# A change to a kernel

A Trainium2 kernel in raw Bass. Each change is traced through the code before it is run; then its result is given, and at the end why.

## The inputs

From the reference program:

~~~python
D_MODEL = 2048
BATCH = 1
SEQ = 256
DEPTH = 1
CONV_CH = 1024
CONV_K = 31
N_HEADS = 8
QK_NOPE = 128
QK_ROPE = 64
V_HEAD = 128
QK_HEAD = QK_NOPE + QK_ROPE
Q_LORA = 768
KV_LORA = 512
ATTN_CH = N_HEADS * V_HEAD
MIX_WIDTH = CONV_CH + ATTN_CH
IN_COLS = 2 * CONV_CH + Q_LORA + KV_LORA + QK_ROPE
ROPE_THETA = 10000.0
Q_BLOCK = 128
D_FF = ((8 * D_MODEL // 3 + 255) // 256) * 256
EPS = 1e-6
POOL_WIDTH = D_MODEL // 2
POOL_WINDOWS = (2, 4, 8, 16)
POOL_GROUP = POOL_WIDTH // len(POOL_WINDOWS)
LRU_WIDTH = D_MODEL // 2
LRU_HEADS = 8
LRU_HEAD_DIM = LRU_WIDTH // LRU_HEADS
CONV_WIDTH = 4
LRU_C = 8.0
MIX_WIDTH_2 = POOL_WIDTH + LRU_WIDTH
IN_PROJ_WIDTH = POOL_WIDTH + 2 * LRU_WIDTH
PEER_HEADS = 8
PEER_N_KEYS = 128
PEER_N_EXPERTS = PEER_N_KEYS * PEER_N_KEYS
PEER_D_KEY = 256
PEER_HALF = PEER_D_KEY // 2
PEER_TOPK = 16
PEER_CHUNK = 128
_drawn_inputs = setup_inputs
def setup_inputs(seed=0):
    out = dict(first_inputs(seed))
    for name, value in second_inputs(seed + 1).items():
        if name != "x":
            out[name + "_2"] = value
    return out
def setup_inputs(seed=0):
    import zlib
    import numpy as np
    out = dict(_drawn_inputs(seed))
    spreads = {}
    factors = {'conv_ln_b': 3.154,
     'norm1_g_2': 3.928,
     'pool_b_2': 7.617,
     'pool_scale_2': 18.987,
     'conv_b_2': 12.506,
     'gate_a_b_2': 64.0,
     'gate_x_b_2': 50.406,
     'norm2_g_2': 30.272,
     'norm_f_g_2': 7.851}
    for name, (base, spread) in spreads.items():
        noise = np.random.default_rng([zlib.crc32(name.encode()), seed]).standard_normal(out[name].shape)
        drawn = base * np.exp(spread * noise) if base else spread * noise
        out[name] = __import__('jax').numpy.asarray(drawn.astype(out[name].dtype))
    for name, factor in factors.items():
        out[name] = (out[name] * factor).astype(out[name].dtype)
    return out
~~~

## The kernel

This version passes the check below. Parts that the changes do not touch are left out, as marked.

~~~python
from contextlib import ExitStack
import numpy as np
import concourse.bass as bass
from concourse import mybir
ALU = mybir.AluOpType
ACT = mybir.ActivationFunctionType
AX = mybir.AxisListType
F32 = mybir.dt.float32
F32R = mybir.dt.float32r
I32 = mybir.dt.int32
U32 = mybir.dt.uint32
P = 128
S = 256
TT = S // P
D = 2048
DT = D // P
CONV_CH = 1024
CT = CONV_CH // P
CONV_K = 31
HEADS = 8
NOPE, ROPE, VH = 128, 64, 128
QK = NOPE + ROPE
QLT = 768 // P
KVT = 512 // P
DFF = 5632
FT = DFF // P
EPS = 1e-6
ROPE_THETA = 10000.0
SCALE = float(QK) ** -0.5
MASKED = -1e30
POOL_WINDOWS = (2, 4, 8, 16)
WMAX = max(POOL_WINDOWS)
LRU_C = 8.0
LCONV = 4
PH = 8
NKEY = 128
TOPK = 16
HSLOTS = TT * TOPK
# ... lines 39 to 45 stand in the diff
    for i in range(len(blocks) + LAG):
        for k in range(TOPK):
            if i < len(blocks):
                order.append(("u", *blocks[i], k))
            if i >= LAG:
                order.append(("v", *blocks[i - LAG], k))
    return order
def row_user(table, t, n, k):
    if table == "u":
        return "dot"
    return "sum" if t == TT - 1 and n >= PH - LAG and k % 2 == 0 else "add"
ROW_ORDER = row_order()
ROW_AT = {what: j for j, what in enumerate(ROW_ORDER)}
ROWS_ALL = 17
ROWS_AT = {0: range(2), 2: range(2, 4), 8: range(4, 6), 20: range(6, 7), 24: range(7, 9), 31: range(9, 11), 37: range(11, 13),
           43: range(13, ROWS_ALL)}
ROWS_FREE = {2: 1, 8: 2, 20: 4, 24: 5, 31: 6, 37: 7, 43: PH}
def row_buffers():
    before, uses, count, plan = {}, {}, {}, []
    ring, base = [], 0
    for j, what in enumerate(ROW_ORDER):
        if j in ROWS_AT:
            turn = (j - base) % len(ring) if ring else 0
            ring, base = [*ROWS_AT[j], *ring[turn:], *ring[:turn]], j
        b = ring[(j - base) % len(ring)]
# ... lines 71 to 74 left out
        before[b] = (user, count[user])
    return plan
ROW_PLAN = row_buffers()
RING = 4
UNIT = 2048
KU = 8
# ... lines 81 to 83 left out
def unit_plan():
# ... lines 85 to 91 left out
    for name, n, split in seq:
        unit[name], piece[name], plain[name] = len(free), n_piece, n_plain
        for _ in range(n):
            loads.append({"uq": 4}.get(name, 1) + (loads[-RING] if len(loads) >= RING else 0))
# ... lines 96 to 111 left out
PARAM_TILES = (
    (("pre_mix_norm", 16), ("q_norm", 6), ("kv_norm", 4), ("conv_b", 8), ("conv_ln_g", 8), ("conv_ln_b", 8),
# ... lines 114 to 119 left out
def param_columns():
    at, col = {}, 0
    for tile in PARAM_TILES:
        for name, rows in tile:
            at[name] = col
            col += rows
    return at, col
def build(nc, A, out):
    PC, NPARAM = param_columns()
    with ExitStack() as ctx:
# ... lines 130 to 134 left out
        for name, words in (("raw", RING * UNIT), ("whi", 4 * 1024), ("wlo", 4 * 1024), ("xhi", DT * S), ("xlo", DT * S),
                            ("res", DT * S), ("tmp", DT * S), ("mix", DT * S), ("arena", 10240), ("rest", 4736), ("spare", 960)):
# ... lines 137 to 140 left out
        raw = sb("raw", "raw", 0, [P, RING, UNIT])
        whi = sb("whi", "whi", 0, [P, 4, KU, P], F32R)
        wlo = sb("wlo", "wlo", 0, [P, 4, KU, P], F32R)
        x_split = sb("x_split", "xhi", 0, [P, DT, 2, S], F32R)
        xhi, xlo = x_split[:, :, 0, :], x_split[:, :, 1, :]
        res = sb("res", "res", 0, [P, DT, S])
        tmp = sb("tmp", "tmp", 0, [P, DT, S])
        mix = sb("mix", "mix", 0, [P, DT, S])
# ... lines 149 to 174 left out
        conv_a = sb("conv_a", "arena", 0, [P, CT, S])
        conv_u = sb("conv_u", "arena", 2048, [P, CT, CPAD + S])
        q_lat = sb("q_lat", "arena", 4336, [P, QLT, S])
        kv_lat = sb("kv_lat", "arena", 5872, [P, KVT, S])
        k_raw = sb("k_raw", "arena", 6896, [P, S])
        sig = sb("sig", "arena", 7152, [P, 2, 2, S])
        sq_ln = sb("sq_ln", "arena", 2048, [P, CT, S])
        rot = sb("rot", "arena", 7152, [P, HEADS // 2, S])
        mean_b = sb("mean_b", "arena", 8176, [P, S])
        angle = sb("angle", "arena", 8432, [P, S])
        cosT = sb("cosT", "arena", 8688, [P, S])
        sinT = sb("sinT", "arena", 8944, [P, S])
        k_pe = sb("k_pe", "arena", 9200, [P, S])
        q_nope = sb("q_nope", "wlo", 2048, [P, HEADS, S])
        q_pe = sb("q_pe", "whi", 3072, [P, HEADS // 2, S])
        k_nope = sb("k_nope", "xlo", 0, [P, HEADS, S])
        v_tok = sb("v_tok", "xlo", 2048, [P, TT, HEADS * VH])
        h_split = sb("h_split", "arena", 0, [P, HCH, 2, S], F32R)
        hhi, hlo = h_split[:, :, 0, :], h_split[:, :, 1, :]
        silu = sb("silu", "arena", 2 * HCH * S, [P, 2, S])
        hid = sb("hid", "arena", 2 * HCH * S + 2 * S, [P, 2, S])
        LPAD = LCONV - 1
        p_u = sb("p_u", "arena", 0, [P, 8, WMAX + S])
        l_x = sb("l_x", "arena", 2176, [P, 8, LPAD + S])
        l_i = sb("l_i", "arena", 2176, [P, 8, S])
        l_gelu = sb("l_gelu", "arena", 4248, [P, 8, S])
        l_xc = sb("l_xc", "arena", 6296, [P, 8, S])
        win = sb("win", "arena", 8344, [P, WMAX + S])
        win2 = sb("win2", "arena", 8616, [P, WMAX + S])
        edge = sb("edge", "arena", 8888, [P, len(POOL_WINDOWS), WMAX])
        p_d = tmp[:, 0:8, :]
        l_m = tmp[:, 8:16, :]
        l_r = mix[:, 8:16, :]
        acc = sb("acc", "arena", 0, [P, TT, D])
# ... lines 209 to 222 stand in the diff
        work = sb("work", "spare", 0, [P, 2, NKEY])
        cand = sb("cand", "spare", 256, [P, TOPK * TOPK])
        cand2 = sb("cand2", "spare", 512, [P, TOPK * TOPK])
        top_v = sb("top_v", "spare", 768, [P, 2, TOPK])
        top_i = sb("top_i", "spare", 800, [P, 2, TOPK], U32)
        top_f = sb("top_f", "spare", 832, [P, 2, TOPK])
        ctop = sb("ctop", "spare", 864, [P, TOPK])
        cpos = sb("cpos", "spare", 880, [P, TOPK], U32)
        cposi = sb("cposi", "spare", 896, [P, 2, TOPK], I32)
        cposf = sb("cposf", "spare", 928, [P, 2, TOPK])
        pl_all = ctx.enter_context(nc.psum_tensor("pl", [P, 2048], F32))
        pg_all = ctx.enter_context(nc.psum_tensor("pg", [P, 2048], F32))
        pl = [pl_all[:, n * 512:(n + 1) * 512] for n in range(4)]
        pg = [pg_all[:, n * 512:(n + 1) * 512] for n in range(4)]
        def parts(pair):
            v = pl_all[:, pair * 1024:(pair + 1) * 1024].rearrange("p (f h s) -> p f h s", f=2, h=2)
            return v[:, :, 0, :], v[:, :, 1, :]
        z_tok = pg_all
        pnorm = pg[3][:, 0:S]
        x_in = [sem(f"x_in{c}") for c in range(4)]
        x_gain = sem("x_gain")
        x_pairs = sem("x_pairs")
        freq_read = sem("freq_read")
        par_in = sem("par_in")
        pos_in = sem("pos_in")
        slot_full = [sem(f"slot_full{n}") for n in range(RING)]
# ... lines 249 to 296 left out
        z_scaled = sem("z_scaled")
# ... lines 298 to 323 left out
        out2_ready = sem("out2_ready")
        out2_added = sem("out2_added")
# ... lines 326 to 369 left out
        def col(name, t=0, n=1):
            return par[:, PC[name] + t:PC[name] + t + n]
        def conv_tap(k, c):
            return col("conv_w_lo", k * CT + c) if k < 16 else col("conv_w_hi", (k - 16) * CT + c)
        def plain(unit, *shape):
            n = int(np.prod(shape))
            v = raw[:, unit % RING, 0:n]
# ... lines 377 to 385 left out
        def _(sp):
            for c in range(4):
                sp.dma_start(res[:, 4 * c:4 * c + 4, :], A["x"][:, 4 * c:4 * c + 4, :]).then_inc(x_in[c], 16)
            sp.dma_start(par[:], A["par"]).then_inc(par_in, 16)
            def slot_free(unit, i=None, step=0):
                if unit < RING:
                    return
                split, count = FREE[unit - RING]
                s = w_lo if split else plain_used
                if i is None:
                    sp.wait_ge(s, count)
                else:
                    sp.wait_ge(s, i * step + (count - step))
            def split_unit(unit, src, k=KU):
                dst = raw[:, unit % RING, 0:k * CG].rearrange("p (k c) -> p k c", k=k)
                sp.dma_start(dst, src).then_inc(slot_full[unit % RING], 16)
            def block_of(w, k0, k, cols, c=CG):
                return w[0, k0 * P:(k0 + k) * P, cols:cols + c].rearrange("(k p) c -> p k c", p=P)
            def group(unit, w, cols):
                for half in range(2):
                    slot_free(unit + half)
                    split_unit(unit + half, block_of(w, half * KU, KU, cols))
            def groups(unit, n, parts, halves_first=False):
                for m in range(4):
                    j, half = (m % 2, m // 2) if halves_first else (m // 2, m % 2)
                    w, cols, step, k0, k = parts[j]
                    slot_free(unit + m)
                    split_unit(unit + m, block_of(w, k0 + half * k, k, cols), k)
                with sp.Fori(1, n) as i:
                    for j, (w, cols, step, k0, k) in enumerate(parts):
                        for half in range(2):
                            u = unit + 2 * j + half
                            slot_free(u + RING, i, 8)
                            src = w[0, (k0 + half * k) * P:(k0 + (half + 1) * k) * P, bass.ds(i * step + cols, CG)]
                            split_unit(u, src.rearrange("(k p) c -> p k c", p=P), k)
            for u in range(UNIT0["kraw"] + 1):
                slot_free(u)
                sp.dma_start(raw[:, u % RING, :], A["w_in"][u]).then_inc(slot_full[u % RING], 16)
                if u == 3:
                    sp.dma_start(angle[:].bitcast(I32), A["positions"].broadcast_to([P, S])).then_inc(pos_in, 16)
            for n in range(HEADS // 2):
                u = UNIT0["ukv"] + n
                c = 2 * (NOPE + VH)
                slot_free(u)
                sp.dma_start(plain(u, KVT, c), block_of(A["w_ukv"], 0, KVT, n * c, c)).then_inc(slot_full[u % RING], 16)
            for m in range(HEADS):
                u, n, half = UNIT0["uq"] + m, m // 2, m % 2
                slot_free(u)
                w = plain(u, QLT // 2, 2 * QK)
                for a in range(2):
                    for at, c, m in ((a * NOPE, 0, NOPE), (2 * NOPE + a * ROPE, NOPE, ROPE)):
                        src = block_of(A["w_uq"], half * QLT // 2, QLT // 2, (2 * n + a) * QK + c, m)
                        sp.dma_start(w[:, :, at:at + m], src).then_inc(slot_full[u % RING], 16)
            groups(UNIT0["out1"], 4, [(A["w_out"], j * CG, 2 * CG, 0, KU) for j in range(2)], True)
            for j, (t0, n) in enumerate(CHUNKS):
                groups(UNIT0[f"gu{j}"], n // 2, [(A[w], t0 * P, CG, 0, KU) for w in ("w_gate", "w_up")], j == 0)
                groups(UNIT0[f"down{j}"], 4, [(A["w_down"], a * CG, 2 * CG, t0, n // 2) for a in range(2)])
            for m in range(4):
                u = UNIT0["in2a"] + m
                slot_free(u)
                split_unit(u, block_of(A["w_in_2"], m // 2 * KU, KU, IN2_COLS[m % 2]))
            for n in range(2, 8):
                group(UNIT0["in2a"] + 2 * n, A["w_in_2"], IN2_COLS[n])
            for n, w in enumerate(("gate_a_w_2", "gate_x_w_2")):
                u = UNIT0["gates"] + n
                slot_free(u)
                sp.dma_start(plain(u, 8, P), A[w][0].rearrange("h p c -> p h c")).then_inc(slot_full[u % RING], 16)
            for n in range(8, 12):
                if n == 11:
                    u = UNIT0["pool"]
                    slot_free(u)
                    sp.dma_start(plain(u, 4, 2, 2 * P), A["pool_w_2"][0].rearrange("g (k p) c -> p g k c", p=P))\
                        .then_inc(slot_full[u % RING], 16)
                group(in2_unit(n), A["w_in_2"], IN2_COLS[n])
            groups(UNIT0["out2"], 4, [(A["w_out_2"], j * CG, 2 * CG, 0, KU) for j in range(2)])
            sp.wait_ge(lru_y, 8)
# ... lines 462 to 470 stand in the diff
                    sp.wait_ge(wq_used, 3)
                sp.dma_start(wq[m][:].rearrange("p k f c -> p (k f c)"), A["peer_wq_2"][m]).then_inc(wq_in[m], 16)
            sp.wait_ge(z_ready, TT)
            sp.dma_start(gain_d[0:1, :], A["norm_f_g_2"].rearrange("(a n) -> a n", a=1)).then_inc(gain_in, 16)
            for t in range(TT):
                for q in range(4):
                    sp.wait_ge(fin_out, 4 * t + q + 1)
                    sp.dma_start(out[0, t * P:(t + 1) * P, q * 512:(q + 1) * 512], acc[:, t, q * 512:(q + 1) * 512])\
                        .then_inc(stored, 16)
            sp.wait_ge(stored, 4 * 16 * TT)
        @block.gpsimd
        def _(pool):
            steps = [0]
            def link(ins):
                steps[0] += 1
                ins.then_inc(const_step, 1)
                pool.wait_ge(const_step, steps[0])
            nc.gpsimd.memset(ones[:], 1.0).then_inc(const_ready, 1)
            link(nc.gpsimd.memset(ident[:], 0.0))
            nc.gpsimd.affine_select(out=ident[:], in_=ident[:], compare_op=ALU.not_equal, fill=1.0, base=0,
                                    pattern=[[-1, P]], channel_multiplier=1).then_inc(const_ready, 1)
            HR = ROPE // 2
            link(nc.gpsimd.memset(rotT[:], 0.0))
            for c in range(0, P, HR):
# ... lines 495 to 512 left out
            for m, name in enumerate(ADDED):
                sq = {"post": mix, "postf": mix}.get(name)
# ... lines 515 to 550 left out
        def _(pe):
# ... lines 552 to 562 left out
            def wide_total(name):
# ... lines 564 to 568 left out
                last = sq_r[:, 1] if name == "n2" else mix[:, 14:16, :]
# ... lines 570 to 572 left out
            def squares(name, g):
# ... lines 574 to 577 left out
                mm(pnorm, ones[:], tmp[:, 2 * g, :], start=(g == 0), stop=False)
                last = mm(pnorm, ones[:], tmp[:, 2 * g + 1, :], start=False, stop=(g == 7))
                if g == 7:
                    last.then_inc(norm_sum, 1)
            def half_group(first, half, banks, xs=x_split, k=KU, i=None, step=0, arriving=None, step_of=4, apart=True, between=None):
                for f in range(2):
# ... lines 584 to 587 left out
                    for t in range(k):
                        w, x = whi[:, n % 4, t, :], half * k + t
# ... lines 590 to 599 left out
                    for t in range(k):
                        last = mm(banks[f][:, 0:S], wlo[:, n % 4, t, :], xs[:, half * k + t, 0, :], start=False,
# ... lines 602 to 609 left out
            def two_groups(piece, arriving, name, apart=True):
                for x in range(KU):
                    if x % 2 == 0:
                        pe.wait_ge(x_lo, SPLITS[arriving] + x // 2 + 1)
                    for q in range(4):
# ... lines 615 to 617 left out
                        w = whi[:, n % 4, x, :]
# ... lines 619 to 627 left out
                for q in range(4):
                    n = piece + q
                    pe.wait_ge(w_lo, n + 1)
                    for x in range(KU):
                        last = mm(pl[q][:, 0:S], wlo[:, n % 4, x, :], x_split[:, x, 0, :], start=False, stop=False,
# ... lines 633 to 644 left out
            for t in range(12):
# ... lines 646 to 649 left out
                last = mm(pnorm, ones[:], tmp[:, t if t < 10 else t + 2, :], start=(t == 0), stop=(t == 11))
# ... lines 651 to 657 left out
            norm_total(NI["kv"], tmp[:, 6:10, :])
# ... lines 659 to 661 left out
            pe.wait_ge(slot_full[u % RING], landed(u))
            pe.wait_ge(in1_ready, 14)
            for t in range(DT):
                last = mm(pl[2][:, 0:S], plain(u, DT, 2 * ROPE)[:, t, :], mix[:, t, :], start=(t == 0), stop=(t == DT - 1))
            last.then_inc(plain_used, 1)
            norm_total(NI["q"], tmp)
            def keys_values(n):
                u = UNIT0["ukv"] + n
                pe.wait_ge(slot_full[u % RING], landed(u))
# ... lines 671 to 681 left out
            def head_queries(n, half):
                u = UNIT0["uq"] + 2 * n + half
                pe.wait_ge(slot_full[u % RING], landed(u))
# ... lines 685 to 734 left out
            prob = tmp[:, 8:12, :].rearrange("p a b -> p (a b)")
            probT = tmp[:, 12:16, :].rearrange("p a b -> p (a b)")
# ... lines 737 to 810 left out
            for n in range(2):
                u = UNIT0["gates"] + n
                pe.wait_ge(slot_full[u % RING], landed(u))
# ... lines 814 to 822 left out
            pe.sem_inc(plain_used, 2)
            layer(PIECE0["in2b"], 1, in2_ready, 8, apart=False)
            pe.wait_ge(in2_ready, 11)
            group(PIECE0["in2b"] + 8, PAIRS[0], apart=False)
            u = UNIT0["pool"]
            pe.wait_ge(slot_full[u % RING], landed(u))
            pe.wait_ge(gates_ready, 16)
            w = plain(u, 4, 2, 2 * P)
            for g in range(4):
                pe.wait_ge(pool_d, 2 * (g + 1))
                if g >= 3:
                    pe.wait_ge(pool_y, 2 * (g - 2))
                for f in range(2):
                    for k in range(2):
                        last = mm(pg[g % 3][:, f * S:(f + 1) * S], w[:, g, k, f * P:(f + 1) * P], p_d[:, 2 * g + k, :],
                                  start=(k == 0), stop=(k == 1))
                last.then_inc(pool_done, 1)
            pe.wait_ge(pool_done, 4)
            pe.sem_inc(plain_used, 1)
            pe.wait_ge(in2_ready, 12)
            group(PIECE0["in2b"] + 12, PAIRS[1], apart=False)
            pe.wait_ge(out2_ready, 1)
            half_group(PIECE0["out2"], 0, PAIRS[0], arriving="out2")
            half_group(PIECE0["out2"] + 2, 1, PAIRS[0], arriving="out2")
            pe.wait_ge(out2_ready, 2)
# ... lines 848 to 854 stand in the diff
                    if half == 0 and tokens[0] == 0:
                        pe.wait_ge(wq_ready, n + 1)
                    w = wq[2 * n + half]
                    pe.wait_ge(wq_in[2 * n + half], 32 if n else 16)
                    for t in range(KU):
                        for f in range(2):
                            first = half == 0 and t == 0 and f == 0 and tokens[0] == 0
                            last = mm(bank[:, f * S + cols:f * S + cols + width], w[:, t, f, :],
                                      mix[:, half * KU + t, cols:cols + width], start=first,
                                      stop=(half == 1 and t == KU - 1), skip_group_check=True)
                    if half == 1:
                        last.then_inc(done, 1)
            def peer_scores(n, tokens=range(TT)):
                if n == 0 and tokens[0] == 0:
                    pe.wait_ge(q0_ready, 1)
                else:
                    pe.wait_ge(wq_ready, n + 3)
                if n >= 2:
                    pe.wait_ge(sc_ready, 2 * (n - 1))
                for t in tokens:
                    for half in range(2):
                        m = 2 * t + half
                        last = mm(pl[2 + n % 2][:, m * P:(m + 1) * P], qh[:, n % 2, half, t * P:(t + 1) * P],
                                  keysT[:, half * PH + n, :], start=True, stop=True)
                last.then_inc(sc_done, 1)
            def token_rows(t):
                pe.wait_ge(norm_inv, NI["n2"] + 1)
                for m in range(4 * t, 4 * t + 4):
                    f4 = m % 4
                    if m == 4:
                        pe.wait_ge(rstd_tok, 1)
                    elif m == 5:
                        pe.wait_ge(sc_ready, 1)
                    elif m >= 6:
                        pe.wait_ge(tok_r, m - 1)
                    bank = pg[f4] if t == 0 else pl[3 - m % 2]
                    for f in range(4):
                        last = nc.tensor.transpose(bank[:, f * P:(f + 1) * P],
# ... lines 893 to 898 stand in the diff
            for t in range(TT):
                last = nc.tensor.transpose(pl[3][:, t * P:(t + 1) * P], rstd[:, t * P:(t + 1) * P], ident[:])
            last.then_inc(rstd_T, 1)
            token_rows(0)
            token_rows(1)
            queries(0, tokens=(1,))
            queries(1)
            pe.wait_ge(tok_r, 8)
            peer_scores(0, (1,))
            peer_scores(1)
            for n in range(2, PH):
                queries(n)
                if n > 2:
                    peer_scores(n - 1)
            peer_scores(PH - 1)
            def add_row(t, n, k):
                b, use, at, _ = ROW_PLAN[ROW_AT["v", t, n, k]]
                pe.wait_ge(diag_ready, at)
                pe.wait_ge(row_full[b], 16 * use)
                final = t == 1 and (n, k) == (PH - 1, TOPK - 1)
                before_final = t == 1 and (n, k) == (PH - 1, TOPK - 3)
                for q in (0, 1, 2) if final else (3, 0, 1, 2):
                    last = mm(pl[q], diag[:, (at - 1) % 4, :], row[b][:, q * 512:(q + 1) * 512],
                              start=(t == 1 and n == 0 and k == 0),
                              stop=(final or t == 0 and (n, k) == (PH - 1, TOPK - 1) or before_final and q == 3),
# ... lines 924 to 941 left out
            for n in range(PH):
                if n == PH - LAG + 1:
# ... lines 944 to 948 left out
        def _(act):
            activation = nc.scalar.activation
            def copy(o, i):
                return nc.scalar.activation(o, i, ACT.Copy)
# ... lines 953 to 966 left out
            def weights_hi(unit, piece, k=KU, i=None, step=0, halves=(0, 1), after=None, parts=(0, 1)):
                for half in halves:
                    u = unit + half
                    act.wait_ge(slot_full[u % RING], landed(u) if i is None else i * (2 * step) + landed(u))
                    w = raw[:, u % RING, 0:k * CG].rearrange("p (k f c) -> p k f c", k=k, f=2)
                    for f in parts:
                        n = piece + 2 * half + f
                        if after:
                            act.wait_ge(hi_used, after)
                        elif n >= 4:
                            act.wait_ge(piece_used, n - 3 if i is None else i * step + (n - 3))
                        copy(whi[:, n % 4, 0:k, :], w[:, :, f, :]).then_inc(w_hi, 1)
            def input_hi(ready, gain, unit, piece, after):
                def square(t):
                    activation(tmp[:, t:t + 2, :], res[:, t:t + 2, :], ACT.Square).then_inc(norm_sq, 1)
                for t in range(0, DT, 2):
                    if t >= 12:
                        weights_hi(unit, piece, halves=(0,), after=after, parts=(t // 2 - 6,))
                    act.wait_ge(ready, t // 2 + 1)
                    activation(xhi[:, t, :], res[:, t, :], ACT.Copy, scale=col(gain, t))
                    activation(xhi[:, t + 1, :], res[:, t + 1, :], ACT.Copy, scale=col(gain, t + 1)).then_inc(x_hi, 1)
                    if t < 12:
                        square(t)
                weights_hi(unit, piece, halves=(1,), after=after, parts=(0,))
                square(12)
                square(14)
                weights_hi(unit, piece, halves=(1,), after=after, parts=(1,))
            for c in range(4):
# ... lines 995 to 1000 stand in the diff
                act.wait_ge(norm_out, t + 2)
                copy(xhi[:, t:t + 2, :], mix[:, t:t + 2, :]).then_inc(x_hi, 1)
                if t == 6:
                    weights_hi(UNIT0["in1"], PIECE0["in1"], halves=(0,), parts=(1,))
            weights_hi(UNIT0["in1"], PIECE0["in1"], halves=(1,))
            def in1_out(g):
                act.wait_ge(piece_used, PIECE0["in1"] + 4 * (g + 1))
                a, b = PAIRS[g % 2]
                if g < 8:
                    j = g // 2
                    if g % 2 == 0:
                        dst, fn = conv_a[:, 2 * j:2 * j + 2, :], ACT.Copy
                    else:
                        dst, fn = sig[:, j % 2], ACT.Sigmoid
                        if j >= 2:
                            act.wait_ge(u_ready, j - 1)
                else:
                    j = g - 8
                    dst, fn = (kv_lat[:, 2 * j:2 * j + 2, :] if j < 2 else q_lat[:, 2 * j - 4:2 * j - 2, :]), ACT.Copy
                activation(dst[:, 0, :], a[:, 0:S], fn)
                activation(dst[:, 1, :], b[:, 0:S], fn).then_inc(in1_ready, 1)
            PAIRS = (pl[0:2], pl[2:4])
            for g in range(1, len(IN1_COLS)):
                weights_hi(UNIT0["in1"] + 2 * g, PIECE0["in1"] + 4 * g)
# ... lines 1025 to 1028 left out
                if g == 10:
                    act.wait_ge(in1_ready, 12)
                    norm_squares(NI["kv"], kv_lat, tmp[:, 6:10, :])
                if g == 11:
# ... lines 1033 to 1035 left out
                    activation(cosT[:], cosT[:], ACT.Sin, bias=halfpi[:], scale=-1.0).then_inc(trig_ready, 1)
# ... lines 1037 to 1039 left out
            norm_squares(NI["q"], q_lat, tmp)
# ... lines 1041 to 1058 left out
            score = tmp[:, 0:4, :].rearrange("p a b -> p (a b)")
            prob = tmp[:, 8:12, :].rearrange("p a b -> p (a b)")
            probT = tmp[:, 12:16, :].rearrange("p a b -> p (a b)")
# ... lines 1062 to 1076 left out
            def outputs(hd):
                act.wait_ge(o_done, hd + 1)
                copy(mix[:, 8 + hd, :], pg[1 + hd % 2][:, 0:S]).then_inc(o_ready, 1)
            def conv_out(tiles):
                for c in tiles:
                    activation(mix[:, c, :], conv_a[:, c, :], ACT.Silu, bias=col("conv_ln_b", c)).then_inc(conv_silu, 1)
            def out1_hi(t):
                copy(xhi[:, t:t + 2, :], mix[:, t:t + 2, :]).then_inc(x_hi, 1)
# ... lines 1085 to 1098 left out
            norm_squares(NI["conv"], mix, conv_a)
# ... lines 1100 to 1105 left out
            activation(sq_ln[:, 0:4, :], mix[:, 8:12, :], ACT.Square).then_inc(norm_sq, 1)
# ... lines 1107 to 1125 left out
            activation(sq_ln[:, 4:8, :], mix[:, 12:16, :], ACT.Square).then_inc(norm_sq, 1)
            weights_hi(u + 2, pc + 4, halves=(0,))
            norm_root(NI["attn"])
            for t in range(8, DT, 2):
# ... lines 1130 to 1132 left out
            def gains(a, name, norm, g, i=None):
                done = sq_count(NI[norm], g)
                act.wait_ge(norm_sq, done if i is None else i * 2 + done)
                for f in range(2):
                    t = 2 * g + f
                    if i is None:
                        d, gain = a[:, t, :], col(name, t)
# ... lines 1140 to 1142 left out
                    last = activation(d, d, ACT.Copy, scale=gain)
# ... lines 1144 to 1161 left out
            layer("out1", 4, out1_copied, out1_ready, tmp, mix, lambda: weights_hi(UNIT0["gu0"], PIECE0["gu0"], halves=(0,)))
# ... lines 1163 to 1166 left out
            for c, (t0, n) in enumerate(CHUNKS):
# ... lines 1168 to 1192 left out
                def down_squares(g, i=None):
# ... lines 1194 to 1196 left out
                    activation(two_tiles(mix, g, i), two_tiles(tmp, g, i), ACT.Square).then_inc(norm_sq, 1)
                    gains(tmp, "post_ffn_norm", "postf", g, i)
# ... lines 1199 to 1212 left out
            activation(small[:, 0:8], small[:, 0:8], ACT.Exp, scale=-1.0).then_inc(lam_exp, 1)
# ... lines 1214 to 1223 left out
            for hd in range(8):
# ... lines 1225 to 1227 left out
                activation(l_r[:, hd, :], pg[hd % 3][:, 0:S], ACT.Sigmoid, bias=col("gate_a_b_2", hd)).then_inc(gates_ready, 1)
                activation(l_i[:, hd, :], pg[hd % 3][:, S:2 * S], ACT.Sigmoid, bias=col("gate_x_b_2", hd)).then_inc(gates_ready, 1)
# ... lines 1230 to 1233 left out
            for hd in range(8):
                activation(l_m[:, hd, :], l_r[:, hd, :], ACT.Tanh, scale=small[:, 16 + hd:17 + hd]).then_inc(decay, 1)
            act.wait_ge(decay, 8)
            for hd in range(8):
                activation(l_r[:, hd, :], l_r[:, hd, :], ACT.Exp, scale=small[:, 8 + hd:9 + hd]).then_inc(decay, 1)
# ... lines 1239 to 1247 left out
            for t in range(0, DT, 4):
                act.wait_ge(*((pool_y, t + 4) if t < 8 else (lru_y, t - 4)))
                copy(xhi[:, t:t + 4, :], mix[:, t:t + 4, :]).then_inc(x_hi, 1)
# ... lines 1251 to 1253 left out
            def query_squares(g, i=None):
                act.wait_ge(z_scaled, g + 1 if i is None else i * 2 + (g + 1))
# ... lines 1256 to 1258 left out
                activation(sq_r[:, g % 2], two_tiles(res, g, i), ACT.Square).then_inc(norm_sq, 1)
# ... lines 1260 to 1285 left out
            def gate_exp(t, n):
                act.wait_ge(sel_max, t * PH + n + 1)
                at = t * HROWS + n * TOPK
                g = gate[:, at:at + TOPK]
                activation(g, g, ACT.Exp, scale=small[:, 56 + t:57 + t]).then_inc(sel_exp, 1)
            def gelu_dots(pair):
                act.wait_ge(dot_done, (pair + 1) * 2 * TOPK)
                d = dots[:, pair * 2 * TOPK:(pair + 1) * 2 * TOPK]
                activation(d, d, ACT.Gelu_apprx_tanh).then_inc(act_ready, 1)
            def weight_matrix(t, n, k):
                at = ROW_PLAN[ROW_AT["v", t, n, k]][2]
                if k <= 1:
                    act.wait_ge(weight_ready, t * PH // 2 + n // 2 + 1)
                if at > 4:
                    act.wait_ge(row_added, at - 4)
                c = t * HROWS + n * TOPK + k
                activation(diag[:, (at - 1) % 4, :], ident[:], ACT.Copy, scale=dots[:, c:c + 1]).then_inc(diag_ready, 1)
            def final_root(t):
                act.wait_ge(fin_inv, t + 1)
                activation(small[:, 36 + t:37 + t], small[:, 34 + t:35 + t], ACT.Sqrt).then_inc(fin_rstd, 1)
            query_copy(0, (0,), q0_done, q0_ready)
            score_copy(0, (0,))
            act.wait_ge(rstd_T, 1)
            copy(small[:, 56:56 + TT], pl[3][:, 0:TT * P].rearrange("p (t c) -> p t c", t=TT)[:, :, 0]).then_inc(rstd_tok, 1)
            for m in range(8):
                act.wait_ge(tok_T, m + 1)
                t, f4 = m // 4, m % 4
                copy(acc[:, t, f4 * 512:(f4 + 1) * 512], pg[f4] if t == 0 else pl[3 - m % 2]).then_inc(tok_r, 1)
            query_copy(0, (1,))
            query_copy(1)
            score_copy(0, (1,))
            score_copy(1)
            query_copy(2)
            for n in range(3, PH):
                query_copy(n)
# ... lines 1321 to 1335 stand in the diff
                t, n = divmod(i - LAG, PH)
# ... lines 1337 to 1343 stand in the diff
            for m, q in enumerate((3, 0, 1, 2)):
                act.wait_ge(y_ready, m + 2)
                activation(pl[q], acc[:, 1, q * 512:(q + 1) * 512], ACT.Square, accum_out=small[:, 40 + q:41 + q])\
                    .then_inc(fin_sq, 1)
            final_root(1)
        @block.vector
        def _(dve):
            V = nc.vector
            steps = [0]
            def link(ins):
                steps[0] += 1
                ins.then_inc(dve_step, 1)
                dve.wait_ge(dve_step, steps[0])
            def norm_inverse(n, d):
                dve.wait_ge(norm_sum, n + 1)
                link(V.tensor_scalar(meansq[:], pnorm, 1.0 / d, EPS, ALU.mult, ALU.add))
                if n:
                    dve.wait_ge(norm_rstd, n)
                V.reciprocal(invms[:], meansq[:]).then_inc(norm_inv, 1)
            def norm_scale(n, d):
                norm_inverse(n, d)
                dve.wait_ge(norm_rstd, n + 1)
            def norm_finish(n, src, gain, dst, d):
                norm_scale(n, d)
                for t in range(NORMS[n][1]):
                    V.scalar_tensor_tensor(dst[:, t, :], src[:, t, :], col(gain, t), rstd[:], ALU.mult, ALU.mult)\
                        .then_inc(norm_out, 1)
            def weights_lo(unit, piece, k=KU, i=None, step=0, between=None, halves=(0, 1), early=False, parts=(0, 1)):
                for half in halves:
                    u = unit + half
                    w = raw[:, u % RING, 0:k * CG].rearrange("p (k f c) -> p k f c", k=k, f=2)
                    for f in parts:
                        n = piece + 2 * half + f
                        dve.wait_ge(w_hi, n + 1 if i is None else i * step + (n + 1))
                        if early:
                            dve.wait_ge(piece_used, n - 3)
                        V.tensor_tensor(wlo[:, n % 4, 0:k, :], w[:, :, f, :], whi[:, n % 4, 0:k, :].bitcast(F32), ALU.subtract)\
                            .then_inc(w_lo, 1)
                        if between:
                            between()
            def input_lo(name, src, tiles=range(0, DT, 4)):
                for t in tiles:
                    dve.wait_ge(x_hi, SPLITS[name] + t // 4 + 1)
                    V.tensor_tensor(xlo[:, t:t + 4, :], src[:, t:t + 4, :], xhi[:, t:t + 4, :].bitcast(F32), ALU.subtract)\
                        .then_inc(x_lo, 1)
            TURN = 2 * np.pi
            T1 = 6.28125
            T2 = float(np.float32(np.round((TURN - T1) * 2.0 ** 21) / 2.0 ** 21))
            T3 = float(np.float32(TURN - T1 - T2))
            MAGIC = 1.5 * 2.0 ** 23
            a_ = angle[:]
            s_ = sinT[:]
            c_ = cosT[:]
            for s, n in ((out2_ready, 2), (wq_ready, 2), (in2_ready, 2), (down_ready, 2), (in1_ready, 2), (out1_ready, 2),
                         (gate_scaled, 1), (mul_ready, 1), (hid_lo, 1)):
                dve.sem_inc(s, n)
            V.memset(conv_u[:, :, 0:CPAD], 0.0)
            for c in (2, 3):
                dve.wait_ge(norm_sq, c + 1)
# ... lines 1403 to 1415 stand in the diff
                        .then_inc(norm_out, 2)
                if t:
                    f = slice(t - 2, t)
                    dve.wait_ge(x_hi, SPLITS["in1"] + t // 2)
                    V.tensor_tensor(xlo[:, f, :], mix[:, f, :], xhi[:, f, :].bitcast(F32), ALU.subtract).then_inc(x_lo, 1)
                if t in (8, 12):
                    weights_lo(UNIT0["in1"], PIECE0["in1"], halves=(0,), parts=(t // 4 - 2,))
            weights_lo(UNIT0["in1"], PIECE0["in1"], halves=(1,))
            taps = []
            n_taps = [0]
            def add_taps(n):
                for k, c in taps[n_taps[0]:n_taps[0] + n]:
                    u = conv_u[:, c, k:k + S]
                    if k == 0:
                        ins = V.tensor_scalar(conv_a[:, c, :], u, conv_tap(0, c), col("conv_b", c), ALU.mult, ALU.add)
                    else:
                        dve.wait_ge(conv_step, n_taps[0] - 1)
                        ins = V.scalar_tensor_tensor(conv_a[:, c, :], u, conv_tap(k, c), conv_a[:, c, :], ALU.mult, ALU.add)
                    ins.then_inc(conv_step, 1)
                    n_taps[0] += 1
            def trig():
                dve.wait_ge(pos_in, 16)
                dve.wait_ge(freq_read, 1)
                link(V.tensor_copy(c_, a_.bitcast(I32)))
                link(V.tensor_scalar(a_, c_, small[:, 32:33], None, ALU.mult))
# ... lines 1441 to 1481 left out
            score = tmp[:, 0:4, :].rearrange("p a b -> p (a b)")
            prob = tmp[:, 8:12, :].rearrange("p a b -> p (a b)")
# ... lines 1484 to 1507 left out
            def finish(n, src, gain):
                dve.wait_ge(norm_rstd, n + 1)
                for t in range(CT):
                    V.scalar_tensor_tensor(src[:, t, :], src[:, t, :], col(gain, t), rstd[:], ALU.mult, ALU.mult).then_inc(norm_out, 1)
            def out1_lo(t):
                dve.wait_ge(x_hi, SPLITS["out1"] + t // 2 + 1)
                V.tensor_tensor(xlo[:, t:t + 2, :], mix[:, t:t + 2, :], xhi[:, t:t + 2, :].bitcast(F32), ALU.subtract)\
# ... lines 1515 to 1532 left out
            finish(NI["conv"], mix, "conv_out_norm")
# ... lines 1534 to 1547 left out
            for t in range(8, DT + 2, 2):
                if t < DT:
                    for f in (t, t + 1):
                        V.scalar_tensor_tensor(mix[:, f, :], mix[:, f, :], col("attn_out_norm", f - 8), rstd[:], ALU.mult, ALU.mult)\
# ... lines 1552 to 1571 left out
            def residual(n, ready, next_gain, name, unit, piece, turn):
                dve.wait_ge(gained, 8 * turn)
                norm_scale(n, D)
                for k in range(9):
                    if k < 8:
                        f = slice(2 * k, 2 * k + 2)
                        V.tensor_tensor(tmp[:, f, :], tmp[:, f, :], rstd[:].unsqueeze(1).broadcast_to([P, 2, S]), ALU.mult)\
                            .then_inc(norm_out, 2)
                        dve.wait_ge(norm_out, tiles_before(n) + 2 * k + 2)
                        V.tensor_tensor(res[:, f, :], res[:, f, :], tmp[:, f, :], ALU.add).then_inc(ready, 1)
                    if k == 8:
                        weights_lo(unit + 2, piece + 4, halves=(0,), early=True, parts=(0,))
                    if k:
                        dve.wait_ge(x_hi, SPLITS[name] + k)
                        for t in (2 * k - 2, 2 * k - 1):
                            last = V.scalar_tensor_tensor(xlo[:, t, :], res[:, t, :], col(next_gain, t), xhi[:, t, :].bitcast(F32),
# ... lines 1588 to 1591 left out
            layer("out1", 4, out1_copied, out1_ready, tmp)
# ... lines 1593 to 1595 left out
            for c, (t0, n) in enumerate(CHUNKS):
# ... lines 1597 to 1628 left out
                if c == 0:
                    norm_scale(NI["ffn"], D)
# ... lines 1631 to 1641 left out
                def down_out(g, i=None):
                    dve.wait_ge(piece_used, pd + 4 * (g + 1) if i is None else i * 8 + (pd + 4 * (g + 1)))
                    d = two_tiles(tmp, g, i)
# ... lines 1645 to 1662 left out
            lam = col("lru_lambda_2", 0, 8)
# ... lines 1664 to 1681 left out
            norm_scale(NI["n1"], D)
# ... lines 1683 to 1699 left out
            def short_conv(c):
                dve.wait_ge(in2_ready, 2 + c // 2 + 1)
                for k in range(LCONV):
                    src, wk = l_x[:, c, k:k + S], col("conv_w_2", k * 8 + c)
                    if k == 0:
                        ins = V.tensor_scalar(l_xc[:, c, :], src, wk, col("conv_b_2", c), ALU.mult, ALU.add)
# ... lines 1706 to 1746 left out
            for g in range(4):
                dve.wait_ge(pool_done, g + 1)
                for f in range(2):
                    t = 2 * g + f
                    V.tensor_scalar(mix[:, t, :], pg[g % 3][:, f * S:(f + 1) * S], col("pool_b_2", t), col("pool_scale_2", t),
# ... lines 1752 to 1756 left out
            for q in range(2):
                input_lo("out2", mix, (4 * q,))
                for hd in range(4 * q, 4 * q + 4):
                    if hd % 2 == 0:
                        dve.wait_ge(gelu_ready, hd // 2 + 1)
                    V.tensor_tensor(mix[:, 8 + hd, :], l_xc[:, hd, :], l_gelu[:, hd, :], ALU.mult).then_inc(lru_y, 1)
            input_lo("out2", mix, (8, 12))
# ... lines 1764 to 1766 left out
            def out2_out(g, i=None):
                dve.wait_ge(piece_used, pc + 4 * (g + 1) if i is None else i * 8 + (pc + 4 * (g + 1)))
                r = two_tiles(res, g, i)
# ... lines 1770 to 1776 left out
                V.tensor_tensor(two_tiles(mix, g, i), two_tiles(res, g, i), gains.unsqueeze(2).broadcast_to([P, 2, S]), ALU.mult)\
                    .then_inc(z_scaled, 1)
# ... lines 1779 to 1786 left out
            norm_scale(NI["n2"], D)
# ... lines 1788 to 1859 left out
            def final_scale(t):
                link(V.tensor_scalar(small[:, 34 + t:35 + t], small[:, 32 + t:33 + t], 1.0 / D, EPS, ALU.mult, ALU.add))
# ... lines 1862 to 1902 left out
            for i in range(2 * PH):
# ... lines 1904 to 1910 left out
                for k in range(TOPK):
# ... lines 1912 to 1918 left out
                    if i == PH + LAG and k == 4:
# ... lines 1920 to 1923 left out
            for n in range(PH - LAG, PH):
# ... lines 1925 to 1927 left out
                if n == PH - LAG + 1:
# ... lines 1929 to 1932 left out
            dve.wait_ge(row_summed, LAG * TOPK // 2)
            V.scalar_tensor_tensor(acc[:, 1, c], row[b][:, c], dots[:, 2 * HROWS - 1:2 * HROWS], acc[:, 1, c], ALU.mult, ALU.add)\
                .then_inc(row_summed, 1)
            dve.wait_ge(row_summed, LAG * TOPK // 2 + 1)
# ... lines 1937 to 1947 left out
def laid_out(inputs):
# ... lines 1949 to 1951 left out
    a["x"] = a["x"][0].T.reshape(DT, P, S).transpose(1, 0, 2)
# ... lines 1953 to 1955 left out
    units = [block(w, half * KU, KU, c, CG).reshape(P, UNIT) for c in IN1_COLS for half in range(2)]
    k = block(w, 0, DT, 2 * CONV_CH + (QLT + KVT) * P, ROPE)
    units.append(np.concatenate([k, k], 2).reshape(P, UNIT))
    a["w_in"] = np.stack(units)
    w = a["peer_wq_2"][0]
    a["peer_wq_2"] = np.stack([block(w, m % 2 * KU, KU, m // 2 * CG, CG).reshape(P, UNIT) for m in range(2 * PH)])
    a["peer_keys_2"] = np.concatenate([a[name][0].transpose(2, 0, 1) for name in ("peer_keys1_2", "peer_keys2_2")], 1)
    return a
def kernel(**inputs):
# ... lines 1965 to 1973 left out
    out = nc.dram_tensor("out", (1, S, D), F32, kind="ExternalOutput").ap()
# ... lines 1975 to 1977 left out
~~~

## The check

Each version is built for the chip and then run in the instruction-level simulator with its race detector on. The run must end, and the outputs must be finite and agree with the reference within bounds. A version can fail by a data race, a semaphore race, a deadlock, NaN or inf, wrong values, a read of memory that it has not written, or a refusal by the build. The simulator fills memory that was never written with NaN and refuses most reads of bytes that still belong to an earlier tile.

## Change 1, to the kernel above

~~~diff
--- before.py
+++ after.py
@@ -39,7 +39,7 @@
 SLOTS = PH * HSLOTS
 NEG = -3.0e38
 HROWS = PH * TOPK
-LAG = 3
+LAG = 2
 def row_order():
     blocks = [(t, n) for t in range(TT) for n in range(PH)]
     order = []
@@ -209,14 +209,14 @@
         keysT = sb("keysT", "tmp", 0, [P, 2 * PH, NKEY])
         gain_d = sb("gain_d", "arena", TT * D + 2 * PH * NKEY, [P, D])
         W0 = UNIT0["out2"] + 16
-        homes = [("res", 0), ("res", D)] + [("raw", (W0 + m) % RING * UNIT) for m in range(4)]
-        homes += [("whi", 0), ("whi", D), ("wlo", 0), ("xlo", 0), ("xlo", D), ("wlo", D), ("tmp", D)]
-        homes += [("arena", 2 * D), ("arena", 4 * D), ("mix", 0), ("mix", D)]
+        ring = [("raw", (W0 + m) % RING * UNIT) for m in range(4)]
+        homes = [("res", 0), ("res", D), ("tmp", D), ("arena", 2 * D), ("arena", 4 * D), ring[0]]
+        homes += [("whi", 0), ("whi", D), ("wlo", 0), ("xlo", 0), ("xlo", D), ("wlo", D), ring[1]]
+        homes += [ring[2], ring[3], ("mix", 0), ("mix", D)]
         row = [sb(f"row{n}", region, start, [P, D]) for n, (region, start) in enumerate(homes)]
         diag = sb("diag", "rest", sq_sum_at, [P, 4, P])
-        wq_homes = [("raw", (W0 + m) % RING * UNIT) for m in range(4)]
-        wq_homes += [("tmp", D), ("arena", 2 * D), ("arena", 4 * D), ("whi", 0), ("whi", D), ("wlo", 0)]
-        wq_homes += [("xlo", 0), ("xlo", D), ("wlo", D), *wq_homes[4:7]]
+        wq_homes = [("tmp", D), ("arena", 2 * D), ("arena", 4 * D), *ring, ("whi", 0), ("whi", D), ("wlo", 0)]
+        wq_homes += [("xlo", 0), ("xlo", D), ("wlo", D), *ring[1:]]
         wq = [sb(f"wq{m}", region, start, [P, KU, 2, P]) for m, (region, start) in enumerate(wq_homes)]
         qh = sq_r
         sc = [sb(f"sc{t}", "xhi", t * 2 * PH * NKEY, [P, PH, 2, NKEY]) for t in range(TT)]
@@ -462,9 +462,9 @@
             sp.dma_start(gain_d[:], A["norm2_g_2"].broadcast_to([P, D])).then_inc(zgain_in, 16)
             sp.wait_ge(pool_done, 4)
             sp.dma_start(keysT[:], A["peer_keys_2"]).then_inc(keys_in, 16)
-            for m in (4, 5, 6, 0, 1, 2, 3, 7, 8, 9, 10, 11, 12, 13, 14):
-                if m < 4:
-                    slot_free(W0 + m)
+            for m in range(15):
+                if 3 <= m < 7:
+                    slot_free(W0 + m - 3)
                 elif m == 7:
                     sp.wait_ge(piece_used, PIECE0["out2"] + 32)
                 elif m >= 13:
@@ -848,7 +848,7 @@
             group(PIECE0["out2"] + 4, PAIRS[1])
             layer(PIECE0["out2"], 4, out2_ready, first=1)
             pe.wait_ge(keys_in, 16)
-            pe.wait_ge(z_scaled, 8)
+            pe.wait_ge(z_scaled, 7)
             def queries(n, halves=(0, 1), tokens=range(TT), done=wq_used):
                 bank, cols, width = pl[n % 2], tokens[0] * P, len(tokens) * P
                 for half in halves:
@@ -893,6 +893,7 @@
                                                    res[:, f4 * 4 + f, t * P:(t + 1) * P], ident[:])
                     last.then_inc(tok_T, 1)
             queries(0, (0,), (0,), q0_done)
+            pe.wait_ge(z_scaled, 8)
             wide_total("n2")
             queries(0, (1,), (0,), q0_done)
             peer_scores(0, (0,))
@@ -995,6 +996,8 @@
                 act.wait_ge(x_in[c], 16)
                 activation(tmp[:, 4 * c:4 * c + 4, :], res[:, 4 * c:4 * c + 4, :], ACT.Square).then_inc(norm_sq, 1)
             act.wait_ge(par_in, 16)
+            for f in range(8, DT):
+                activation(mix[:, f, :], res[:, f, :], ACT.Copy, scale=col("pre_mix_norm", f)).then_inc(x_gain, 1)
             weights_hi(UNIT0["in1"], PIECE0["in1"], halves=(0,), parts=(0,))
             norm_root(NI["x"])
             for t in range(0, DT, 2):
@@ -1321,15 +1324,19 @@
                 if n == 3:
                     late_query_weights(15)
                 score_copy(n - 1)
+                if n == 5:
+                    gate_exp(0, 0)
+                    gate_exp(0, 1)
+                if n == 6:
+                    gelu_dots(0)
             score_copy(PH - 1)
-            gate_exp(0, 0)
             for i in range(2 * PH + LAG):
                 if i == PH + LAG:
                     act.wait_ge(row_added, HROWS)
                     copy(acc[:, 0, :], pl_all[:]).then_inc(y_ready, 1)
                     act.wait_ge(y_ready, 1)
                     activation(pl_all[:], acc[:, 0, :], ACT.Square, accum_out=small[:, 32:33]).then_inc(fin_sq, 1)
-                if i % 2 == 0 and 2 <= i <= 2 * PH:
+                if i % 2 == 0 and 4 <= i <= 2 * PH:
                     gelu_dots(i // 2 - 1)
                 if i == 2 * PH:
                     activation(small[:, 60:61], halfpi[:], ACT.Sqrt)
@@ -1337,7 +1344,7 @@
                 for k in range(TOPK):
                     if i >= LAG and row_user("v", t, n, k) == "add":
                         weight_matrix(t, n, k)
-                    if k == 9 and i + 1 < 2 * PH:
+                    if k == 9 and 2 <= i + 1 < 2 * PH:
                         gate_exp(*divmod(i + 1, PH))
                     if k == 7 and i == PH + LAG:
                         final_root(0)
@@ -1403,13 +1410,13 @@
                 a = 4 * c
                 V.tensor_tensor(tmp[:, a:a + 2, :], tmp[:, a:a + 2, :], tmp[:, a + 2:a + 4, :], ALU.add).then_inc(x_pairs, 1)
             dve.wait_ge(par_in, 16)
-            for c in range(4):
+            for c in range(2):
                 f = slice(4 * c, 4 * c + 4)
                 dve.wait_ge(x_in[c], 16)
                 V.tensor_tensor(mix[:, f, :], res[:, f, :], col("pre_mix_norm", 4 * c, 4).unsqueeze(2).broadcast_to([P, 4, S]), ALU.mult)\
                     .then_inc(x_gain, 1)
             norm_scale(NI["x"], D)
-            dve.wait_ge(x_gain, 4)
+            dve.wait_ge(x_gain, 10)
             for t in range(0, DT + 2, 2):
                 if t < DT:
                     V.tensor_tensor(mix[:, t:t + 2, :], mix[:, t:t + 2, :], rstd[:].unsqueeze(1).broadcast_to([P, 2, S]), ALU.mult)\
~~~

### Trace

1. Hunks in order.
 - `LAG` 3→2: affects `row_order`, `row_user`, `ROW_PLAN`, and the ACT, DVE and PE loops.
 - `homes` and `wq_homes` are permuted over raw, tmp, arena, whi, wlo, xlo and mix.
 - SP loads `wq` as 0..14, with the slot test moved to m = 3..6.
 - PE waits `z_scaled` 7 before the first query and 8 before `wide_total("n2")`.
 - ACT takes the gain of x for tiles 8..15 and increments `x_gain` 8 times.
 - `gate_exp(0,0)`, `gate_exp(0,1)` and `gelu_dots(0)` move into the n loop. The gelu bound becomes 4 and the exp bound 2.
 - DVE does two gain chunks and waits `x_gain` 10.

2. Homes of the weights. New `wq`: 0 tmp D, 1 arena 2D, 2 arena 4D, 3..6 ring0..ring3, 7 whi 0, 8 whi D, 9 wlo 0, 10 xlo 0, 11 xlo D, 12 wlo D, 13..15 ring1..ring3. `queries(n)` reads 2n and 2n+1. A reload of ring1 and ring2 by m = 13, 14 must follow the reads of wq4 and wq5, both by query 2. `queries(0,(0,),...)` increments `q0_done`, and token 1 of query 0 gives `wq_used` 1, so query 2 gives 3. `sp.wait_ge(wq_used, 3)` stands at m ≥ 13. wq15 overwrites wq6 (query 3). It is issued by `late_query_weights(15)`, whose body is left out; the old wq15 also overwrote wq6, so the needed count of 4 is unchanged.

3. First loads. m = 0, 1, 2 go to tmp D, arena 2D and arena 4D with no slot wait. Their old users are `l_m` (tmp 8:16), `l_gelu` and `l_xc` (arena 4248..8343) and `win`, `win2`, `edge`. SP has already passed `sp.wait_ge(lru_y, 8)` and `sp.wait_ge(pool_done, 4)`. The eight `lru_y` products are the last readers of `l_xc` and `l_gelu`, and the pooled inputs precede `pool_done`. For m = 3, `slot_free(W0 + 0)` guards `ring[0]`, which is the home of slot W0 % RING; m = 6 guards `ring[3]`. The index shift matches the home shift.

4. Homes of the rows against `ROWS_FREE`, if those counts are `wq_used`.
 - j=2: rows 2,3 = tmp D, arena 2D = wq0,1, count 1.
 - j=8: rows 4,5 = arena 4D, ring0 = wq2,3, count 2; ring0 is not reloaded.
 - j=20: row 6 = whi 0 = wq7, count 4.
 - j=24: rows 7,8 = whi D, wlo 0 = wq8,9, count 5.
 - j=31: rows 9,10 = xlo = wq10,11, count 6.
 - j=37: rows 11,12 = wlo D, ring1 = wq12,13, count 7.
 - j=43: ring2, ring3 and mix = wq14,15 and the query input, count 8.

 All agree. Overlaps: `acc` is arena 0..4095, `gain_d` is 6144..8191, and arena 2D ends at 6143. Neither touches a row.

5. Does the ring growth at j = 37 and 43 survive a shorter lead? With LAG 2 the first 32 entries are u, then u and v alternate, so growth now falls inside the alternation. `ring` is rebuilt as the new rows followed by the rotated old ones, which is independent of kind, and `before[b]` records the previous user with its count. v0 at j=33 sits in its buffer until ACT leaves the n loop, but `query_copy(7)` needs no v row, so no cycle closes.

6. The split wait on `z_scaled`. `queries(0,(0,),(0,))` writes `pl[0]` and reads mix tiles 0..7. Those tiles need groups 0..3. `pl[0]` is last read for group 6 (`PAIRS[0]`); group 7 uses `pl[2:4]`. `z_scaled` 7 is group 6's product, which reads the `res` that group 6's evacuation produced; the ordering between them is in left-out lines. DVE may still read `pl[2:4]` meanwhile, in other banks. The Trainium skill page on PSUM names collisions by bank and quadrant, so a different bank is clear. The second half reads tiles 8..15 after the new wait on 8.

7. Gain on ACT. `activation(mix[:, f, :], res[:, f, :], ACT.Copy, scale=col(...))` has a per-partition scale, legal for ACTIVATE by the skill page on ScalarE. ACT waited all four `x_in[c]` and `par_in` before it. DVE writes tiles 0..7 and ACT 8..15, so they are disjoint. Increments are 8 + 2 = 10, and the wait is 10, so no subset can meet it. The in-place scaling by `rstd` follows that wait. No other printed waiter on `x_gain` appears.

8. The moved exps. At n=5, `gate_exp(0,0)` needs `sel_max` 1 and `gate_exp(0,1)` needs 2. Scores 0..4 are copied by then, and `query_copy(5)` means `wq_used` 6, so gathers to j=31 are not held by PE. `small[:, 56:58]` was written before `rstd_tok`. Exps: blocks 0 and 1 here, block i+1 for i = 1..14, 16 in all, each once.

9. The moved gelu. At n=6, `gelu_dots(0)` waits `dot_done` 32, that is u entries 0..31. The last row among them needs count 6, already met. PE meanwhile can run `queries(7)`, since `wq_ready` 8 comes from `query_copy(5)`. Could DVE need something ACT has not issued? Block 2's exp now follows this gelu, where it used to precede it. If DVE waits for block 2's `sel_exp` inside its second trip, before dot 32, ACT and DVE lock. The DVE lines that decide this are left out. The later pattern says gelu(p) follows exp of block 2p+2, so this first trip is the one inversion. Printed lines show no such DVE wait.

10. The main loop with LAG 2. At i=2 the v of block 0 needs `weight_ready` 1, fed by the early gelu. At i=4, gelu(1) is issued before `weight_matrix(0,2,0)`, which needs 2; its 64 dots are from DVE trips 0..3. At i=16 gelu(7) precedes block 14, which needs 8. DVE's place for the pair product is left out. With 17 rows, a product within the first half of the trip still leaves room for the u rows it needs.

11. The ends. Token 0's copy at i=10 waits `row_added` 128; v of block 7 is at i=9, so that is met. `final_root(0)` at i=10, k=7 pairs with DVE's `i == PH + LAG and k == 4`. Sums: n = 6, 7 with even k give 16 = `LAG * TOPK // 2`. The events at `PH - LAG + 1` become n=7, printed on both PE and DVE; this is still time 2*PH+1. `before_final` and `final` have odd k, so both stay with PE.

12. Weighing. Every memory move closes against its count, and the semaphore totals close. The riskiest new access is the reuse of ring1..ring3 by weights and rows, closed by `sp.wait_ge(wq_used, 3)` for m = 13, 14, the unchanged count of 4 for wq15 and the `ROWS_FREE` counts. The remaining doubt is a deadlock from the exp and gelu inversion, or from a DVE step tied to the old lag, both in left-out lines. The forecast is a pass.

Verdict before the run: it passes the check (chance of passing: 72 in 100).

### Result

The version passed the check. It also gave the right result on a Trainium2 chip.

## Why change 1 passed

A near version failed with a data race:

~~~text
PsumBankConflict: PSUM bank conflict (core 0): PE WRITE(pl) and the earlier DVE READ(pl) both use PSUM bank 0, partitions 0-31, and nothing orders them: the earlier instruction is DVE instruction #1369 and engine PE is only synchronized with DVE instructions through #1367.
Prior Instruction I-13198 : DVE TensorTensor wait:S[out2_added]>=R[DVE_tmp_13195] out=[dt.float32@res_53_set:R[DVE_tmp_13193][[4096, 128], [1, 512]]] in=[dt.float32@res_53_set:R[DVE_tmp_13193][[4096, 128], [1, 512]], dt.float32@pl_set+256:[[2048, 128], [512, 2], [1, 256]]] op=AluOpType.add  update:S[out2_ready]++1
[cut]
~~~

From that version to this one:

~~~diff
--- before.py
+++ after.py
@@ -849,5 +849,5 @@
             layer(PIECE0["out2"], 4, out2_ready, first=1)
             pe.wait_ge(keys_in, 16)
-            pe.wait_ge(z_scaled, 4)
+            pe.wait_ge(z_scaled, 7)
             def queries(n, halves=(0, 1), tokens=range(TT), done=wq_used):
                 bank, cols, width = pl[n % 2], tokens[0] * P, len(tokens) * P
~~~

The easiest place to break was the early start of the next phase: `queries(0, (0,), (0,), q0_done)` runs before the eighth group is scaled. It writes `pl[0]`, the low bank of `PAIRS[0]`, which even out2 groups also use. Its operand needs little: `mix` tiles 0 to 7 come from groups 0 to 3, so `z_scaled` 4 would satisfy the data. The bank needs more: group 6 must have left it.

`pe.wait_ge(z_scaled, 7)` gives that, because the seventh increment belongs to group 6's product, which takes the sum in `res`. Group 7 uses `pl[2:4]`, so its evacuation may still run; the second half and `wide_total("n2")` sit behind `pe.wait_ge(z_scaled, 8)`.

The near version differs only in the count, 4. Its message shows a PE write in bank 0 against a DVE add that reads `pl_set+256` with step 512, count 2: the upper halves of banks 0 and 1, hence pair 0. The add updates `out2_ready`; PE was synchronised only through #1367, the read is #1369. Likely that is group 6's evacuation.

The deciding rule, two engines on one bank and quadrant must be ordered, stands in the PSUM page of the Trainium skill and in the message.

The trace in hindsight. Step 6 decided it: it separated the need for tiles 0 to 7 (groups 0 to 3) from the need for `pl[0]` (group 6), which is the gap between 4 and 7. Two details slip, neither touching the verdict: in step 2 the call `queries(0, (0,), (0,), q0_done)` does not increment `q0_done`, since the increment stands under `if half == 1` and so comes from the later call for half 1; and step 3's list of old users omits the tails of `l_x` and `l_i`, which reach past arena 4096 into the home at 2D. Step 6 left the order of evacuation and product to unprinted lines, step 2 the body of `late_query_weights`, step 8 that of `query_copy`, and steps 9 to 11 the DVE row loop. The pass settles, for this program, the doubt about `gelu_dots(0)` ahead of block 2's exp, and the one about DVE steps tied to the old lag: neither deadlocks. The recounts hold: `x_gain` 2 + 8 = 10, 16 exps, 16 summed rows.

To carry over. When a wait is lowered so that a matmul starts earlier, count separately what its operands need and when the last access by another engine leaves the PSUM bank it writes; where this one wait guards both, it must cover the larger of the two.
